# A change to a kernel

A Trainium2 kernel in Tile for eight cores. Each change is traced through the code before it is run; then its result is given, and at the end why.

## The inputs

From the reference program:

~~~python
D_MODEL = 1024
BATCH = 1
SEQ = 256
DEPTH = 2
ROPE_THETA = 10000.0
LN_EPS = 1e-5
ATT_GROUPS = ((128, 1), (512, 4), (2048, 16))
ATT_HEADS_PER_GROUP = 4
ATT_HEADS = ATT_HEADS_PER_GROUP * len(ATT_GROUPS)
ATT_HEAD_DIM = 128
ATT_BLOCK = 128
ATT_OUT = ATT_HEADS_PER_GROUP * ATT_HEAD_DIM
LRU_WIDTH = D_MODEL
LRU_BLOCKS = 16
LRU_BLOCK_DIM = LRU_WIDTH // LRU_BLOCKS
CONV_WIDTH = 4
LRU_C = 8.0
RET_HEADS = 4
RET_DK = 256
RET_DV = 256
RET_CHUNK = 128
PEER_HEADS = 8
PEER_NKEYS = 128
PEER_EXPERTS = PEER_NKEYS * PEER_NKEYS
PEER_QDIM = 256
PEER_TOPK = 16
PEER_BLOCK = 128
DEEPNORM_ALPHA = (2 * DEPTH) ** 0.25
DEEPNORM_BETA = (8 * DEPTH) ** -0.25
IN_SPLITS = (ATT_HEADS * ATT_HEAD_DIM,) * 3 + (LRU_WIDTH,) * 2 + (RET_HEADS * RET_DK, RET_HEADS * RET_DK, RET_HEADS * RET_DV, RET_HEADS * RET_DV) + (D_MODEL,) * 3
D_IN = sum(IN_SPLITS)
BR_SPLITS = (ATT_OUT, LRU_WIDTH, RET_HEADS * RET_DV)
D_BR = sum(BR_SPLITS)
~~~

The reference program's inputs, by name, type and shape, before any split over the cores:

~~~text
x: bfloat16 [1, 256, 1024]
w_in: bfloat16 [2, 1024, 13824]
conv_w: bfloat16 [2, 4, 1024]
conv_b: bfloat16 [2, 1024]
lru_wa: bfloat16 [2, 16, 64, 64]
lru_ba: bfloat16 [2, 1024]
lru_wx: bfloat16 [2, 16, 64, 64]
lru_bx: bfloat16 [2, 1024]
lru_lambda: bfloat16 [2, 1024]
w_branch: bfloat16 [2, 2560, 1024]
w_out: bfloat16 [2, 1024, 1024]
ln1_g: bfloat16 [2, 1024]
ln1_b: bfloat16 [2, 1024]
peer_wq: bfloat16 [2, 1024, 2048]
peer_k1: bfloat16 [2, 8, 128, 128]
peer_k2: bfloat16 [2, 8, 128, 128]
peer_u: bfloat16 [2, 16384, 1024]
peer_v: bfloat16 [2, 16384, 1024]
ln2_g: bfloat16 [2, 1024]
ln2_b: bfloat16 [2, 1024]
~~~

## The kernel

This version passes the check below.

~~~python
import math
import numpy as np
import ml_dtypes
import concourse.bass as bass
from concourse import mybir
from concourse.kernels.custom_comms import mesh
dt = mybir.dt
BF, F32, U32 = dt.bfloat16, dt.float32, dt.uint32
AF = mybir.ActivationFunctionType
ALU = mybir.AluOpType
AX = mybir.AxisListType
ALPHA = 4.0 ** 0.25
EPS = 1e-5
GROUPS = [list(range(8))]
ALL8 = ("core_a", "core_b", "hbm")
def input_shard_spec():
    last = (None, ALL8)
    return {
        "conv_w": (None, None, ALL8), "conv_b": last, "lru_ba": last, "lru_bx": last, "lru_lambda": last,
        "lru_wa": (None, ALL8, None, None), "lru_wx": (None, ALL8, None, None),
        "w_branch": (None, None, ALL8), "w_out": (None, ALL8, None),
        "peer_wq": (None, None, ALL8), "peer_k1": (None, ALL8, None, None), "peer_k2": (None, ALL8, None, None),
        "peer_u": (None, ALL8, None), "peer_v": (None, ALL8, None),
    }
def _consts():
    t = np.arange(256, dtype=np.float64)
    inv_a = 10000.0 ** (-np.arange(0, 128, 2) / 128.0)
    ang = inv_a[:, None] * t[None]
    CA = np.concatenate([np.cos(ang), np.cos(ang)], 0)
    SA = np.concatenate([-np.sin(ang), np.sin(ang)], 0)
    inv_r = 10000.0 ** (-np.arange(0, 256, 2) / 256.0)
    angr = inv_r[:, None] * t[None]
    CR, SR = np.cos(angr), np.sin(angr)
    rot = np.zeros((128, 128))
    rot[(np.arange(128) + 64) % 128, np.arange(128)] = 1
    out = []
    p = np.arange(128)
    for c in range(8):
        s, h = c % 2, c // 2
        own = slice(s * 128, s * 128 + 128)
        q = s * 128 + p
        k = np.arange(256)
        d = q[:, None] - k[None]
        masks = [(d >= 0) & (d <= 128), (d >= 0) & (d % 4 == 0), (d >= 0) & (d % 16 == 0)]
        m = np.concatenate([np.where(x, 0.0, -1e30) for x in masks], 1)
        lg = math.log(1.0 - 2.0 ** (-5.0 - h))
        dm = []
        for jt in range(2):
            diff = q[None, :] - (jt * 128 + p)[:, None]
            dm.append(np.where(diff >= 0, np.exp(np.maximum(diff, 0) * lg), 0.0) / 16.0)
        dm = np.concatenate(dm, 1)
        out.append(np.concatenate([
            np.eye(128), rot, np.tile(np.arange(128.0), (128, 1)), CA, SA, CA[:, own], SA[:, own], CR, SR, CR[:, own], SR[:, own],
            m, dm], 1))
    return np.stack(out).astype(ml_dtypes.bfloat16)
def kernel(tc, ins, outs):
    nc = tc.nc
    V, S, P, T = nc.vector, nc.scalar, nc.gpsimd, nc.tensor
    pid = nc.sync.partition_id()
    pid_t = T.partition_id()
    pid_v = V.partition_id()
    cn = _consts()
    ncol = cn.shape[2]
    cdram = nc.inline_tensor(cn, name="consts")
    names = [("ident", 128), ("rot", 128), ("iota", 128), ("CA", 256), ("SA", 256), ("CAo", 128), ("SAo", 128), ("CR", 256), ("SR", 256),
             ("CRo", 128), ("SRo", 128), ("mask", 768), ("dm", 256)]
    def bcast(ap, dim, n):
        ap = ap.unsqueeze(dim)
        shp = list(ap.shape)
        shp[dim] = n
        return ap.broadcast_to(shp)
    with tc.manual_schedule(engines={mybir.EngineType.Activation, mybir.EngineType.PE, mybir.EngineType.SP}), tc.sbuf_pool(name="cst", bufs=1) as cp, tc.sbuf_pool(name="w", bufs=1) as wp, \
            tc.sbuf_pool(name="act", bufs=1) as ap_, tc.sbuf_pool(name="ov", bufs=1) as ov, \
            tc.psum_pool(name="ps", bufs=6) as pp, tc.psum_pool(name="tp", bufs=2) as tp:
        def psum(shape=None, dtype=F32):
            n = 512 if dtype == F32 else 1024
            return pp.tile([128, n], dtype, name="ps")
        def tpsum(dtype=F32):
            return tp.tile([128, 512 if dtype == F32 else 1024], dtype, name="tps")
        offs = {}
        top = {"M": 0, "P": 0}
        TAGS = {"r_kc256": "l_ix", "r_ks256": "l_a2", "ot0": "l_xc", "ot1": "a_kb", "xo0": "a_sm", "xo1": "tgm", "m_g": "a_sm", "yc_all": "xtc"}
        def size(shape, dtype):
            n = 1
            for v in shape[1:]:
                n *= v
            n *= 2 if dtype == BF else 4
            return -(-n // 32) * 32
        def reserve(ph, name, nbytes):
            offs[name] = top[ph]
            top[ph] += nbytes
        for n_, b_ in (("oh2_0", 2048), ("oh1_0", 2048), ("oh2_1", 2048), ("oh1_1", 2048), ("gs0", 4096), ("p_s0", 1024), ("p_s1", 1024),
                       ("p_s2", 1024), ("p_q0", 512), ("p_q1", 512), ("p_pkT0", 768), ("p_pkT1", 768), ("gs1", 4096), ("gr0", 4096),
                       ("gr1", 4096), ("gel", 8192)):
            reserve("P", n_, b_)
        offs["xtok"] = offs["gr1"]
        MSET = {"xtc", "tgm", "m_g", "m_b0", "m_b1", "ya", "ya_all", "yb_all", "yc_all"}
        def act(shape, dtype, name, bufs=1):
            if bufs == 1:
                ph = "P" if name[:2] in ("p_", "oh") or name in offs else "M" if name[:2] in ("a_", "r_", "l_") or name in MSET or name in TAGS else None
                if ph:
                    key = TAGS.get(name, name)
                    if key not in offs:
                        reserve(ph, key, size(shape, dtype))
                    return ov.tile(shape, dtype, name=name, offset=offs[key])
            return ap_.tile(shape, dtype, name=name, bufs=bufs)
        def coll(out, in_, stream=None, **kw):
            mesh.tile_mesh_einops_device(tc, out, in_, replica_groups=GROUPS, stream=stream, **kw)
        x2 = ins["x"][:].rearrange("o (a p) d -> p (o a) d", p=128)
        xtok = act([128, 2, 1024], BF, "xtok")
        cst = cp.tile([128, ncol], BF, name="cst")
        c_ = {}
        off = 0
        for n, w in names:
            c_[n] = cst[:, off:off + w]
            off += w
        ident = c_["ident"]
        recent, depth = [], [2]
        def gate(ap):
            g = cp.tile([1, 8], ap.dtype, name="gate", bufs=4)
            nc.sync.dma_start(out=g[:], in_=ap)
        def load(out, in_, probe):
            if len(recent) >= depth[0] and len(recent) % 2 == 0:
                gate(recent[-depth[0]])
            nc.sync.dma_start(out=out, in_=in_)
            recent.append(probe)
        def load0(out, in_, probe):
            nc.sync.dma_start(out=out, in_=in_)
        def load_win(l, part):
            wv = ins["w_in"][l].rearrange("(k p) c -> p k c", p=128)
            j128 = (pid // 2) * 128
            j256 = (pid // 2) * 256
            spec = {"ak": [(j128 + 1536 + g * 512, 128) for g in range(3)], "aq": [(j128 + g * 512, 128) for g in range(3)],
                    "av": [(j128 + 3072 + g * 512, 128) for g in range(3)], "rk": [(j256 + 7680, 256)], "rq": [(j256 + 6656, 256)],
                    "rv": [(j256 + 8704, 256)], "rg": [(j256 + 9728, 256)], "lx": [(pid * 128 + 4608, 128)],
                    "lg": [(pid * 128 + 5632, 128)], "g": [(pid * 128 + 10752 + i * 1024, 128) for i in range(3)]}
            for name in part:
                tot = sum(w for _, w in spec[name])
                t = wp.tile([128, 8, tot], BF, name="w_" + name)
                o = 0
                for base, w in spec[name]:
                    dma = load if l else load0
                    for kh in ((0, 4), (4, 8)) if l else ((0, 8),):
                        dma(t[:, kh[0]:kh[1], o:o + w], wv[:, kh[0]:kh[1], bass.ds(base, w)], t[0:1, kh[0], o:o + 8])
                    o += w
                W[name] = t
        def load_post(l, part):
            for name in part:
                if name == "wo":
                    W[name] = t = wp.tile([128, 1024], BF, name=name)
                    load(t[:], ins["w_out"][l], t[0:1, 0:8])
                elif name == "wq":
                    W[name] = t = wp.tile([128, 8, 256], BF, name=name)
                    load(t[:], ins["peer_wq"][l].rearrange("(k p) c -> p k c", p=128), t[0:1, 0, 0:8])
                else:
                    if name == "wba":
                        W["wb"] = wp.tile([128, 20, 128], BF, name="wb")
                    t = W["wb"]
                    a, b = {"wba": (0, 4), "wbb": (4, 12), "wbc": (12, 20)}[name]
                    load(t[:, a:b, :], ins["w_branch"][l, a * 128:b * 128, :].rearrange("(k p) c -> p k c", p=128), t[0:1, a, 0:8])
        vt = wp.tile([128, 16, 1024], BF, name="vt")
        def load_uv(which, l, qs):
            for q in qs:
                load(vt[:, q, :], ins[which][l, q * 128:(q + 1) * 128, :], vt[0:1, q, 0:8])
        ut = wp.tile([128, 16, 8, 128], BF, name="ut")
        UT = [ut[:, e] for e in range(16)]
        def trans_u(e, eng="V", big=0):
            pt = psum(dtype=BF) if big else tpsum(BF)
            for k in range(8):
                T.transpose(pt[:, k * 128:(k + 1) * 128], vt[:, e, k * 128:(k + 1) * 128], ident)
            dst = UT[e].rearrange("p k t -> p (k t)")
            if eng == "S":
                S.copy(dst, pt[:])
            else:
                V.tensor_copy(dst, pt[:])
        W = {}
        csrc = cdram[bass.ds(pid, 1)].rearrange("o p c -> p (o c)")
        nc.sync.dma_start(out=xtok[:], in_=x2)
        nc.sync.dma_start(out=cst[:, 0:384], in_=csrc[:, 0:384])
        prow = cp.tile([80, 128], BF, name="prow")
        S.dma_start(out=prow[0:8, :], in_=ins["conv_w"][:].rearrange("l w c -> (l w) c"))
        for i, n in enumerate(["conv_b", "lru_ba", "lru_bx", "lru_lambda"]):
            S.dma_start(out=prow[8 + 2 * i:10 + 2 * i, :], in_=ins[n][:])
        for i, n in enumerate(["ln1_g", "ln1_b", "ln2_g", "ln2_b"]):
            S.dma_start(out=prow[16 + 16 * i:32 + 16 * i, :], in_=ins[n][:].rearrange("l (k c) -> (l k) c", c=128))
        load_win(0, ["lx", "lg", "ak"])
        bd = cp.tile([128, 2, 2, 128], BF, name="bd")
        P.memset(bd[:], 0.0)
        for i, n in enumerate(["lru_wa", "lru_wx"]):
            for g in range(2):
                P.dma_start(out=bd[g * 64:g * 64 + 64, :, i, g * 64:g * 64 + 64], in_=ins[n][:, g].rearrange("l i o -> i l o"))
        kraw = cp.tile([128, 2, 2, 128], BF, name="kraw")
        for i, n in enumerate(["peer_k1", "peer_k2"]):
            P.dma_start(out=kraw[:, :, i, :], in_=ins[n][:, 0].rearrange("l k c -> k l c"))
        load_win(0, ["rk"])
        nc.sync.dma_start(out=cst[:, 384:], in_=csrc[:, 384:])
        load_win(0, ["aq", "rq", "av", "rv", "rg", "g"])
        TB = 8
        one = cp.tile([128, 128], BF, name="one")
        V.memset(one[:], 1.0 / 1024)
        epst = cp.tile([128, 2], F32, name="epst")
        V.memset(epst[:, 0:1], EPS)
        V.memset(epst[:, 1:2], 1.0)
        iotaM = cp.tile([128, 128, TB], BF, name="iotaM")
        P.tensor_copy(iotaM[:], bcast(c_["iota"], 2, TB))
        iotaU = cp.tile([128, 128], U32, name="iotaU")
        P.tensor_copy(iotaU[:], c_["iota"])
        prm = cp.tile([128, 80], F32, name="prm")
        hb = cp.tile([128, 2, 4], F32, name="hb")
        spl = cp.tile([128, 2], F32, name="spl")
        kT = cp.tile([128, 2, 2, 128], BF, name="kT")
        def new_xt():
            return act([128, 2, 8, 8, 16], BF, "xT", bufs=2)
        def new_xres(h):
            return act([128, 8, 16], F32, f"xres{h}", bufs=2)
        xT = new_xt()
        for a in range(2):
            pst = psum(dtype=BF)
            for k in range(8):
                T.transpose(pst[:, k * 128:(k + 1) * 128], xtok[:, a, k * 128:(k + 1) * 128], ident)
            src = pst[:].rearrange("p (k r t) -> p r k t", k=8, r=8)
            if a:
                S.copy(xT[:, a], src)
            else:
                V.tensor_copy(xT[:, a], src)
        xres = [new_xres(0), new_xres(1)]
        def setup_params():
            pst = tpsum(BF)
            T.transpose(pst[:, 0:80], prow[:], ident[0:80, 0:80])
            V.tensor_copy(prm[:], pst[:, 0:80])
            for l in range(2):
                S.activation(spl[:, l:l + 1], prm[:, 14 + l:15 + l], AF.Softplus, scale=-1.0)
            for l in range(2):
                V.tensor_scalar(out=hb[:, l, 0:1], in0=prm[:, 10 + l:11 + l], scalar1=0.5, scalar2=None, op0=ALU.mult)
                V.tensor_scalar(out=hb[:, l, 1:2], in0=prm[:, 12 + l:13 + l], scalar1=0.5, scalar2=None, op0=ALU.mult)
                V.tensor_scalar(out=hb[:, l, 2:3], in0=spl[:, l:l + 1], scalar1=-4.0, scalar2=None, op0=ALU.mult)
                V.tensor_scalar(out=hb[:, l, 3:4], in0=spl[:, l:l + 1], scalar1=4.0, scalar2=None, op0=ALU.mult)
        def setup_rest(xT):
            for a in range(2):
                V.tensor_copy(xres[a][:], xT[:, a, bass.ds(pid_v, 1), :, :].rearrange("p o k t -> p (o k) t"))
            pst = tpsum(BF)
            for l in range(2):
                for i in range(2):
                    T.transpose(pst[:, (l * 2 + i) * 128:(l * 2 + i + 1) * 128], kraw[:, l, i, :], ident)
            S.copy(kT[:].rearrange("p a b c -> p (a b c)"), pst[:, 0:512])
        def lnset():
            S.preload_act_table_set("natural_log_exp_and_others")
        def rs_send(h, psA, psB):
            yp = act([128, 8, 8, 16], BF, f"yp{h}")
            ypv = yp[:].rearrange("p s k t -> p k s t")
            S.copy(ypv[:, 0:4], psA[:].rearrange("p (k s t) -> p k s t", k=4, s=8))
            vB = psB[:].rearrange("p (k s t) -> p k s t", k=4, s=8)
            S.copy(ypv[:, 4:6], vB[:, 0:2])
            V.tensor_copy(ypv[:, 6:8], vB[:, 2:4])
            yr = act([128, 8, 128], BF, f"yr{h}")
            coll(yr[:], yp[:].rearrange("p s k t -> p s (k t)"), stream=f"s{h}", rearrange="R p S f -> S p R f")
            return yr, yp
        class Norm:
            def __init__(m, l, n, res):
                m.l, m.n, m.res = l, n, res
                m.yr, m.yp, m.ps, m.y, m.yb, m.st, m.d, m.xb, m.new = ({} for _ in range(9))
            def sum(m, h):
                m.ps[h] = tpsum()
                for r in range(8):
                    T.matmul(m.ps[h][:, 0:128], lhsT=ident, rhs=m.yr[h][:, r, :], start=r == 0, stop=r == 7)
            def mk_y(m, h):
                m.y[h] = y = act([128, 8, 16], F32, f"y{h}")
                m.yb[h] = yb = act([128, 2, 8, 16], BF, f"lnyb{h}")
                yv = m.ps[h][:, 0:128].rearrange("p (k t) -> p k t", k=8)
                V.scalar_tensor_tensor(out=yb[:, 0], in0=m.res[h][:], scalar=ALPHA, in1=yv, op0=ALU.mult, op1=ALU.add)
                S.activation(yb[:, 1], yb[:, 0], AF.Square)
                V.scalar_tensor_tensor(out=y[:], in0=m.res[h][:], scalar=ALPHA, in1=yv, op0=ALU.mult, op1=ALU.add)
            def mm(m, h):
                ps = tpsum()
                for k in range(8):
                    T.matmul(ps[:, 0:32], lhsT=one[:], rhs=m.yb[h][:, :, k, :], start=k == 0, stop=k == 7)
                m.ps[h] = ps
            def stats(m, h):
                ps = m.ps[h]
                m.st[h] = st = act([128, 4, 16], F32, f"lnst{h}")
                V.tensor_copy(st[:, 0, :], ps[:, 0:16])
                V.tensor_tensor(out=st[:, 1, :], in0=st[:, 0, :], in1=st[:, 0, :], op=ALU.mult)
                V.tensor_tensor(out=st[:, 2, :], in0=ps[:, 16:32], in1=st[:, 1, :], op=ALU.subtract)
                V.tensor_scalar(out=st[:, 2, :], in0=st[:, 2, :], scalar1=0.0, scalar2=EPS, op0=ALU.max, op1=ALU.add)
                S.activation(st[:, 3, :], st[:, 2, :], AF.Ln)
                S.activation(st[:, 3, :], st[:, 3, :], AF.Exp, scale=-0.5)
            def norm(m, h):
                n, l, st = m.n, m.l, m.st[h]
                g = bcast(prm[:, 16 + n * 16 + l * 8:24 + n * 16 + l * 8], 2, 16)
                b = bcast(prm[:, 32 + n * 16 + l * 8:40 + n * 16 + l * 8], 2, 16)
                m.d[h] = d = act([128, 8, 16], F32, f"lnd{h}")
                V.tensor_tensor(out=d[:], in0=m.y[h][:], in1=bcast(st[:, 0, :], 1, 8), op=ALU.subtract)
                V.tensor_tensor(out=d[:], in0=d[:], in1=g, op=ALU.mult)
                V.tensor_tensor(out=d[:], in0=d[:], in1=bcast(st[:, 3, :], 1, 8), op=ALU.mult)
                m.xb[h] = xb = act([128, 8, 16], BF, f"lnxb{h}")
                V.tensor_tensor(out=xb[:], in0=d[:], in1=b, op=ALU.add)
            def residual(m, h):
                n, l = m.n, m.l
                m.new[h] = new_xres(h)
                V.tensor_tensor(out=m.new[h][:], in0=m.d[h][:], in1=bcast(prm[:, 32 + n * 16 + l * 8:40 + n * 16 + l * 8], 2, 16), op=ALU.add)
        def ag_x(xTn, h, xb):
            coll(xTn[:, h].rearrange("p r k t -> p r (k t)"), xb[:].rearrange("p k t -> p (k t)"), stream=f"s{h}", repeat="R p f -> S p R f")
        def xrhs(xT, h, k):
            return xT[:, :, :, k, :].rearrange("p h r t -> p (h r) t") if h == 2 else xT[:, h, :, k, :]
        def tok(h):
            return slice(0, 256) if h == 2 else slice(h * 128, h * 128 + 128)
        def projT(out, w, col, xT, h):
            for k in range(8):
                T.matmul(out, lhsT=w[:, k, col:col + 128], rhs=xrhs(xT, h, k), start=k == 0, stop=k == 7)
        def xown_rhs(xT, k):
            return xT[:, bass.ds(pid_t % 2, 1), :, k, :].rearrange("p o r t -> p (o r) t")
        def xown_ap(xtc, k):
            return xtc[:, bass.ds(pid_t % 2, 1), k, :].rearrange("p o t -> p (o t)")
        class Mix:
            def __init__(m, l, xT):
                m.l, m.xT = l, xT
                m.lxp = act([128, 259], F32, "l_xp")
                m.xc = act([128, 256], F32, "l_xc")
                m.xcb = act([128, 256], BF, "l_xcb")
                m.kb = act([128, 3, 256], BF, "a_kb")
                m.kt1 = act([128, 3, 256], BF, "a_kt1")
                m.kt2 = act([128, 3, 256], BF, "a_kt2")
                m.kr = act([128, 3, 256], BF, "a_kr")
                m.rkb = act([128, 2, 256], BF, "r_kb")
                m.rkr = act([128, 2, 256], BF, "r_ko")
                m.av = act([128, 2, 384], BF, "a_v")
                m.rv = act([128, 2, 256], BF, "r_v")
                V.memset(m.lxp[:, 0:3], 0.0)
                m.xtc = act([128, 2, 8, 128], BF, "xtc")
            def xcopy(m, h):
                V.tensor_copy(m.xtc[:, h].rearrange("p k (r t) -> p r k t", r=8), m.xT[:, h])
            def lx(m, h):
                ps = psum()
                sl = tok(h)
                n = sl.stop - sl.start
                projT(ps[:, 0:n], W["lx"], 0, m.xT, h)
                S.copy(m.lxp[:, 3 + sl.start:3 + sl.stop], ps[:, 0:n])
            def conv(m, h):
                l, sl = m.l, tok(h)
                cw = lambda w: prm[:, l * 4 + w:l * 4 + w + 1]
                V.tensor_scalar(out=m.xc[:, sl], in0=m.lxp[:, sl.start:sl.stop], scalar1=cw(0), scalar2=prm[:, 8 + l:9 + l], op0=ALU.mult, op1=ALU.add)
                for w in range(1, 4):
                    V.scalar_tensor_tensor(out=m.xc[:, sl], in0=m.lxp[:, sl.start + w:sl.stop + w], scalar=cw(w), in1=m.xc[:, sl], op0=ALU.mult, op1=ALU.add)
                V.tensor_copy(m.xcb[:, sl], m.xc[:, sl])
            def ak(m, h):
                sl = tok(h)
                n = sl.stop - sl.start
                for g0, ng in (((0, 2), (2, 1)) if h == 2 else ((0, 3),)):
                    ps = psum()
                    for g in range(ng):
                        projT(ps[:, g * n:(g + 1) * n], W["ak"], (g0 + g) * 128, m.xT, h)
                    (V.tensor_copy if h == 1 else S.copy)(m.kb[:, g0:g0 + ng, sl], ps[:, 0:ng * n].rearrange("p (g t) -> p g t", g=ng))
            def ak_rope(m, h):
                sl = tok(h)
                n = sl.stop - sl.start
                V.tensor_tensor(out=m.kt1[:, :, sl], in0=m.kb[:, :, sl], in1=bcast(c_["CA"][:, sl], 1, 3), op=ALU.mult)
                for g0, ng in (((0, 2), (2, 1)) if h == 2 else ((0, 3),)):
                    ps = psum()
                    T.matmul(ps[:, 0:ng * n], lhsT=c_["rot"], rhs=m.kb[:, g0:g0 + ng, sl], start=True, stop=True)
                    V.tensor_tensor(out=m.kt2[:, g0:g0 + ng, sl], in0=ps[:, 0:ng * n].rearrange("p (g t) -> p g t", g=ng), in1=bcast(c_["SA"][:, sl], 1, ng), op=ALU.mult)
                V.tensor_tensor(out=m.kr[:, :, sl], in0=m.kt1[:, :, sl], in1=m.kt2[:, :, sl], op=ALU.add)
            def rk(m, h):
                sl = tok(h)
                n = sl.stop - sl.start
                ps = psum()
                for u in range(2):
                    projT(ps[:, u * n:(u + 1) * n], W["rk"], u * 128, m.xT, h)
                S.copy(m.rkb[:, :, sl], ps[:, 0:2 * n].rearrange("p (u t) -> p u t", u=2))
            def rope2(m, o, src, c, s, nm):
                n = list(c.shape)[1]
                a = act([128, 2, n], BF, f"{nm}c{n}")
                b = act([128, 2, n], BF, f"{nm}s{n}")
                V.tensor_tensor(out=a[:], in0=src, in1=bcast(c, 1, 2), op=ALU.mult)
                V.tensor_tensor(out=b[:], in0=src, in1=bcast(s, 1, 2), op=ALU.mult)
                V.tensor_tensor(out=o[:, 0, :], in0=a[:, 0, :], in1=b[:, 1, :], op=ALU.subtract)
                V.tensor_tensor(out=o[:, 1, :], in0=b[:, 0, :], in1=a[:, 1, :], op=ALU.add)
            def rk_rope(m, h):
                sl = tok(h)
                m.rope2(m.rkr[:, :, sl], m.rkb[:, :, sl], c_["CR"][:, sl], c_["SR"][:, sl], "r_k")
            def vals(m, h):
                ps = psum()
                for k in range(8):
                    T.matmul(ps[:, 0:384], lhsT=m.xtc[:, h, k, :], rhs=W["av"][:, k, :], start=k == 0, stop=k == 7)
                S.copy(m.av[:, h, :], ps[:, 0:384])
            def rvals(m, h):
                ps = psum()
                for k in range(8):
                    T.matmul(ps[:, 0:256], lhsT=m.xtc[:, h, k, :], rhs=W["rv"][:, k, :], start=k == 0, stop=k == 7)
                S.copy(m.rv[:, h, :], ps[:, 0:256])
            def gproj(m):
                m.psr = psum()
                for i in range(2):
                    T.matmul(m.psr[:, i * 256:(i + 1) * 256], lhsT=bd[:, m.l, i, :], rhs=m.xcb[:], start=True, stop=True)
            def gates(m):
                hbl = lambda i: hb[:, m.l, i:i + 1]
                m.th = act([128, 2, 256], F32, "l_th")
                for i in range(2):
                    S.activation(m.th[:, i, :], m.psr[:, i * 256:(i + 1) * 256], AF.Tanh, scale=0.5, bias=hbl(i))
                m.tn = act([128, 256], F32, "l_tn")
                S.activation(m.tn[:], m.th[:, 0, :], AF.Tanh, scale=hbl(3), bias=hbl(3))
            def la_(m):
                hbl = lambda i: hb[:, m.l, i:i + 1]
                m.la = act([128, 256], F32, "l_a")
                S.activation(m.la[:], m.th[:, 0, :], AF.Exp, scale=hbl(2), bias=hbl(2))
            def aq(m):
                m.qb = act([128, 3, 128], BF, "a_qb")
                m.psq = psum()
                for g in range(3):
                    for k in range(8):
                        T.matmul(m.psq[:, g * 128:(g + 1) * 128], lhsT=W["aq"][:, k, g * 128:(g + 1) * 128], rhs=xown_rhs(m.xT, k), start=k == 0, stop=k == 7)
                S.copy(m.qb[:].rearrange("p g t -> p (g t)"), m.psq[:, 0:384])
            def aq_rope(m):
                qt1 = act([128, 3, 128], BF, "a_qt1")
                qt2 = act([128, 3, 128], BF, "a_qt2")
                m.qr = act([128, 3, 128], BF, "a_qr")
                ps = psum()
                T.matmul(ps[:, 0:384], lhsT=c_["rot"], rhs=m.qb[:].rearrange("p g t -> p (g t)"), start=True, stop=True)
                V.tensor_tensor(out=qt1[:], in0=m.qb[:], in1=bcast(c_["CAo"], 1, 3), op=ALU.mult)
                V.tensor_tensor(out=qt2[:], in0=ps[:, 0:384].rearrange("p (g t) -> p g t", g=3), in1=bcast(c_["SAo"], 1, 3), op=ALU.mult)
                V.tensor_tensor(out=m.qr[:], in0=qt1[:], in1=qt2[:], op=ALU.add)
            def rq(m):
                m.rqb = act([128, 2, 128], BF, "r_qb")
                ps = psum()
                for u in range(2):
                    for k in range(8):
                        T.matmul(ps[:, u * 128:(u + 1) * 128], lhsT=W["rq"][:, k, u * 128:(u + 1) * 128], rhs=xown_rhs(m.xT, k), start=k == 0, stop=k == 7)
                S.copy(m.rqb[:].rearrange("p u t -> p (u t)"), ps[:, 0:256])
            def rq_rope(m):
                m.rqr = act([128, 2, 128], BF, "r_qo")
                m.rope2(m.rqr, m.rqb[:], c_["CRo"], c_["SRo"], "r_q")
            def mask(m):
                m.pss = [psum(), psum()]
                T.matmul(m.pss[0][:], lhsT=ident, rhs=c_["mask"][:, 0:512], start=True, stop=False)
                T.matmul(m.pss[1][:, 0:256], lhsT=ident, rhs=c_["mask"][:, 512:768], start=True, stop=False)
            def scores(m):
                pss = m.pss
                for g in range(3):
                    T.matmul(pss[g // 2][:, (g % 2) * 256:(g % 2 + 1) * 256], lhsT=m.qr[:, g, :], rhs=m.kr[:, g, :], start=False, stop=g > 0)
            def smax(m):
                m.mx = mx = act([128, 8], F32, "a_mx")
                V.reduce_max(out=mx[:, 0:1], in_=m.pss[0][:], axis=AX.X)
                V.reduce_max(out=mx[:, 1:2], in_=m.pss[1][:, 0:256], axis=AX.X)
                sc = 128.0 ** -0.5
                V.tensor_scalar(out=mx[:, 2:3], in0=mx[:, 0:1], scalar1=mx[:, 1:2], scalar2=-sc, op0=ALU.max, op1=ALU.mult)
                m.pb = act([128, 768], BF, "a_p")
                S.activation(m.pb[:, 0:512], m.pss[0][:], AF.Exp, bias=mx[:, 2:3], scale=sc, accum_out=mx[:, 3:4])
                S.activation(m.pb[:, 512:768], m.pss[1][:, 0:256], AF.Exp, bias=mx[:, 2:3], scale=sc, accum_out=mx[:, 4:5])
            def pnorm(m):
                mx = m.mx
                V.tensor_tensor(out=mx[:, 5:6], in0=mx[:, 3:4], in1=mx[:, 4:5], op=ALU.add)
                V.reciprocal(mx[:, 6:7], mx[:, 5:6])
                V.tensor_scalar(out=m.pb[:], in0=m.pb[:], scalar1=mx[:, 6:7], scalar2=None, op0=ALU.mult)
            def recur1(m):
                m.a2 = a2 = act([128, 256], F32, "l_a2")
                V.tensor_tensor(out=a2[:], in0=m.la[:], in1=m.la[:], op=ALU.mult)
                V.scalar_tensor_tensor(out=a2[:], in0=a2[:], scalar=1.0, in1=m.tn[:], op0=ALU.add, op1=ALU.mult)
                V.tensor_scalar(out=a2[:], in0=a2[:], scalar1=1e-18, scalar2=None, op0=ALU.max)
                m.sq = act([128, 256], F32, "l_sq")
                S.activation(m.sq[:], a2[:], AF.Ln)
                S.activation(m.sq[:], m.sq[:], AF.Exp, scale=0.5)
                m.ix = act([128, 256], F32, "l_ix")
                V.scalar_tensor_tensor(out=m.ix[:], in0=m.th[:, 1, :], scalar=1.0, in1=m.xc[:], op0=ALU.add, op1=ALU.mult)
            def recur2(m):
                V.scalar_tensor_tensor(out=m.ix[:], in0=m.ix[:], scalar=0.5, in1=m.sq[:], op0=ALU.mult, op1=ALU.mult)
                m.hh = act([128, 256], F32, "l_h")
                V.tensor_tensor_scan(out=m.hh[:], data0=m.la[:], data1=m.ix[:], initial=0.0, op0=ALU.mult, op1=ALU.add)
            def rscores(m):
                ps = psum()
                for jt in range(2):
                    for u in range(2):
                        T.matmul(ps[:, jt * 128:(jt + 1) * 128], lhsT=m.rkr[:, u, jt * 128:(jt + 1) * 128], rhs=m.rqr[:, u, :], start=u == 0, stop=u == 1)
                m.rp = act([128, 256], BF, "r_p")
                V.tensor_tensor(out=m.rp[:], in0=ps[:, 0:256], in1=c_["dm"], op=ALU.mult)
            def attn_t(m):
                pst = psum(dtype=BF)
                for i in range(6):
                    T.transpose(pst[:, i * 128:(i + 1) * 128], m.pb[:, i * 128:(i + 1) * 128], ident)
                m.pT = act([128, 768], BF, "a_pT")
                V.tensor_copy(m.pT[:], pst[:, 0:768])
            def attn_o(m):
                psy = psum()
                for i in range(6):
                    g, kt = i // 2, i % 2
                    T.matmul(psy[:, 0:128], lhsT=m.av[:, kt, g * 128:(g + 1) * 128], rhs=m.pT[:, i * 128:(i + 1) * 128], start=i == 0, stop=i == 5)
                ya = m.ya_s = act([128, 128], BF, "ya")
                V.tensor_copy(ya[:], psy[:, 0:128])
                m.ya_all = act([128, 8, 128], BF, "ya_all")
                coll(m.ya_all[:], ya[:], stream="s0", repeat="R p f -> S p R f")
            def rgate(m):
                m.psg = psum()
                for k in range(8):
                    T.matmul(m.psg[:, 0:256], lhsT=xown_ap(m.xtc, k), rhs=W["rg"][:, k, :], start=k == 0, stop=k == 7)
            def ret_o(m):
                m.pso = pso = psum()
                for jt in range(2):
                    T.matmul(pso[:, 0:256], lhsT=m.rp[:, jt * 128:(jt + 1) * 128], rhs=m.rv[:, jt, :], start=jt == 0, stop=jt == 1)
                bst = act([128, 6], F32, "r_bst")
                V.bn_stats(bst[:], pso[:, 0:256])
                m.mv = mv = act([128, 4], F32, "r_mv")
                V.bn_aggr(mv[:, 0:2], bst[:])
                S.activation(mv[:, 2:3], mv[:, 1:2], AF.Ln, bias=epst[:, 0:1])
                S.activation(mv[:, 3:4], mv[:, 2:3], AF.Exp, scale=-0.5)
            def ret_z(m):
                m.zr = act([128, 256], F32, "r_z")
                V.tensor_scalar(out=m.zr[:], in0=m.pso[:, 0:256], scalar1=m.mv[:, 0:1], scalar2=m.mv[:, 3:4], op0=ALU.subtract, op1=ALU.mult)
            def silu(m):
                thg = act([128, 256], F32, "r_thg")
                S.activation(thg[:], m.psg[:, 0:256], AF.Exp, scale=-1.0)
                S.activation(thg[:], thg[:], AF.Ln, bias=epst[:, 1:2])
                S.activation(thg[:], thg[:], AF.Exp, scale=-1.0)
                V.tensor_tensor(out=thg[:], in0=thg[:], in1=m.psg[:, 0:256], op=ALU.mult)
                m.thg = thg
            def ycm(m):
                m.yc = act([128, 256], BF, "r_yc")
                V.tensor_tensor(out=m.yc[:], in0=m.zr[:], in1=m.thg[:], op=ALU.mult)
            def send_c(m):
                pst = psum(dtype=BF)
                for u in range(2):
                    T.transpose(pst[:, u * 128:(u + 1) * 128], m.yc[:, u * 128:(u + 1) * 128], ident)
                ycT = m.yc_s = act([128, 256], BF, "r_ycT")
                V.tensor_copy(ycT[:], pst[:, 0:256])
                m.yc_all = act([128, 8, 256], BF, "yc_all")
                coll(m.yc_all[:], ycT[:], stream="s2", repeat="R p f -> S p R f")
            def lgproj(m, h):
                m.gb = getattr(m, "gb", {})
                m.gb[h] = psum()
                projT(m.gb[h][:, 0:128], W["lg"], 0, m.xT, h)
            def mgproj(m, h):
                for i in range(3):
                    projT(m.gb[h][:, (i + 1) * 128:(i + 2) * 128], W["g"], i * 128, m.xT, h)
            def lgelu(m):
                m.gl = act([128, 256], F32, "l_gl")
                for h in range(2):
                    S.activation(m.gl[:, tok(h)], m.gb[h][:, 0:128], AF.Gelu)
            def lgate(m):
                yb = m.yb_s = act([128, 256], BF, "l_yb")
                V.tensor_tensor(out=yb[:], in0=m.hh[:], in1=m.gl[:], op=ALU.mult)
                m.yb_all = act([128, 8, 256], BF, "yb_all")
                coll(m.yb_all[:], yb[:], stream="s1", repeat="R p f -> S p R f")
            def mgate(m, h):
                if h == 0:
                    m.tg = act([128, 2, 3, 128], F32, "tgm")
                S.activation(m.tg[:, h], m.gb[h][:, 128:512].rearrange("p (i t) -> p i t", i=3), AF.Exp, scale=-1.0)
            def mgl(m, h):
                S.activation(m.tg[:, h], m.tg[:, h], AF.Ln, bias=epst[:, 1:2])
                S.activation(m.tg[:, h], m.tg[:, h], AF.Exp, scale=-1.0)
            def merge_a(m):
                m.psm = [psum(), psum()]
                for h in range(2):
                    for j in range(4):
                        T.matmul(m.psm[h][:, 0:128], lhsT=W["wb"][:, j, :], rhs=m.ya_all[:, 2 * j + h, :], start=j == 0, stop=j == 3)
            def merge_b(m):
                for h in range(2):
                    for j in range(8):
                        T.matmul(m.psm[h][:, 128:256], lhsT=W["wb"][:, 4 + j, :], rhs=m.yb_all[:, j, h * 128:(h + 1) * 128], start=j == 0, stop=j == 7)
                m.mg = act([128, 3, 256], F32, "m_g")
                for h in range(2):
                    sl = slice(h * 128, h * 128 + 128)
                    V.tensor_tensor(out=m.mg[:, 0:2, sl], in0=m.tg[:, h, 0:2], in1=m.psm[h][:, 0:256].rearrange("p (i t) -> p i t", i=2), op=ALU.mult)
                V.tensor_tensor(out=m.mg[:, 0, :], in0=m.mg[:, 0, :], in1=m.mg[:, 1, :], op=ALU.add)
            def merge_c(m, hh):
                wb = W["wb"]
                sl = slice(hh * 128, hh * 128 + 128)
                for j in range(8):
                    h, u = j // 2, j % 2
                    T.matmul(m.psm[hh][:, 256:384], lhsT=wb[:, 12 + j, :], rhs=m.yc_all[:, 2 * h + hh, u * 128:(u + 1) * 128], start=j == 0, stop=j == 7)
                V.tensor_tensor(out=m.mg[:, 2, sl], in0=m.tg[:, hh, 2], in1=m.psm[hh][:, 256:384], op=ALU.mult)
                m.mb = getattr(m, "mb", {})
                m.mb[hh] = mb = act([128, 128], BF, f"m_b{hh}")
                V.tensor_tensor(out=mb[:], in0=m.mg[:, 0, sl], in1=m.mg[:, 2, sl], op=ALU.add)
            def wout(m, h):
                mb = m.mb[h]
                pA, pB = psum(), psum()
                for k in range(8):
                    T.matmul((pA if k < 4 else pB)[:, (k % 4) * 128:(k % 4 + 1) * 128], lhsT=W["wo"][:, k * 128:(k + 1) * 128], rhs=mb[:], start=True, stop=True)
                return rs_send(h, pA, pB)
        RECT = ((0, 1, 16), (1, 3, 8), (4, 12, 3))
        NC = sum(na * nb for _, na, nb in RECT)
        class Peer:
            def __init__(m, l, x1):
                m.l, m.x1 = l, x1
                m.gel = act([128, 2, 16, 128], BF, "gel")
                m.pps = {}
                m.pr, m.gs, m.gr = [None, None], [None, None], [None, None]
                m.pk, m.scs, m.qT, m.oo, m.py = {}, {}, {}, {}, {}
            def q(m, h):
                ps = tpsum()
                for u in range(2):
                    projT(ps[:, u * 128:(u + 1) * 128], W["wq"], u * 128, m.x1, h)
                m.qT[h] = act([128, 2, 128], BF, f"p_q{h}")
                S.copy(m.qT[h][:].rearrange("p u t -> p (u t)"), ps[:, 0:256])
            def sc(m, h):
                ps = tpsum()
                for u in range(2):
                    T.matmul(ps[:, u * 128:(u + 1) * 128], lhsT=m.qT[h][:, u, :], rhs=kT[:, m.l, u, :], start=True, stop=True)
                m.scs[h] = act([128, 2, 128], F32, f"p_s{h}")
                V.scalar_tensor_tensor(out=m.scs[h][:].bitcast(U32), in0=ps[:, 0:256].rearrange("p (r k) -> p r k", r=2).bitcast(U32), scalar=0xFFFFFF80,
                                       in1=bcast(iotaU[:], 1, 2), op0=ALU.bitwise_and, op1=ALU.bitwise_or)
            def pre(m, b, h):
                if b not in m.pps:
                    m.pps[b] = psum()
                sl = tok(h)
                for i in range(2):
                    projT(m.pps[b][:, i * 256 + sl.start:i * 256 + sl.stop], UT[b * 2 + i], 0, m.x1, h)
            def gelu(m, b):
                S.activation(m.gel[:, :, b * 2:b * 2 + 2, :].rearrange("p h e t -> p e h t"), m.pps[b][:].rearrange("p (e h t) -> p e h t", e=2, h=2), AF.Gelu)
            def route(m, h):
                scs = m.scs[h]
                sc2 = act([128, 2, 128], F32, "p_s2")
                v16 = act([128, 2, 16], F32, "p_v")
                i16 = act([128, 2, 16], U32, "p_i")
                vs = act([128, 2, 16], F32, "p_vs")
                cand = act([128, NC], F32, "p_c")
                cand2 = act([128, NC], F32, "p_c2")
                idt = act([128, NC], U32, "p_id")
                cv = act([128, 16], F32, "p_cv")
                cvt = act([128, 16], F32, "p_cvt")
                ab = act([128, 2, 16], U32, "p_ab")
                m.pk[h] = pk = act([128, 3, 16], BF, f"p_pk{h}")
                sm4 = act([128, 4], F32, "p_sm")
                ge = act([128, 16], F32, "p_g")
                for u in range(2):
                    V.max(v16[:, u, 0:8], scs[:, u, :])
                for u in range(2):
                    V.match_replace(out=sc2[:, u, :], in_to_replace=v16[:, u, 0:8], in_values=scs[:, u, :], imm_value=-3e38)
                for u in range(2):
                    V.max(v16[:, u, 8:16], sc2[:, u, :])
                V.tensor_scalar(out=i16[:, 0, :], in0=v16[:, 0, :].bitcast(U32), scalar1=127, scalar2=7, op0=ALU.bitwise_and, op1=ALU.logical_shift_left)
                V.tensor_scalar(out=vs[:, 0, :], in0=v16[:, 0, :], scalar1=v16[:, 0, 0:1], scalar2=-1.0, op0=ALU.subtract, op1=ALU.add)
                V.tensor_scalar(out=i16[:, 1, :], in0=v16[:, 1, :].bitcast(U32), scalar1=127, scalar2=None, op0=ALU.bitwise_and)
                V.tensor_scalar(out=vs[:, 1, :], in0=v16[:, 1, :], scalar1=v16[:, 1, 0:1], scalar2=None, op0=ALU.subtract)
                for t, src, op in ((idt, i16, ALU.bitwise_or), (cand, vs, ALU.add)):
                    off = 0
                    for a0, na, nb in RECT:
                        V.tensor_tensor(out=t[:, off:off + na * nb].rearrange("p (a b) -> p a b", a=na), in0=bcast(src[:, 0, a0:a0 + na], 2, nb),
                                        in1=bcast(src[:, 1, 0:nb], 1, na), op=op)
                        off += na * nb
                V.scalar_tensor_tensor(out=cand[:].bitcast(U32), in0=cand[:].bitcast(U32), scalar=0xFFFFC000, in1=idt[:],
                                       op0=ALU.bitwise_and, op1=ALU.bitwise_or)
                V.max(cv[:, 0:8], cand[:])
                V.match_replace(out=cand2[:], in_to_replace=cv[:, 0:8], in_values=cand[:], imm_value=-3e38)
                V.max(cv[:, 8:16], cand2[:])
                V.tensor_scalar(out=cvt[:].bitcast(U32), in0=cv[:].bitcast(U32), scalar1=0xFFFFC000, scalar2=None, op0=ALU.bitwise_and)
                S.activation(ge[:], cvt[:], AF.Exp, bias=epst[:, 1:2], accum_out=sm4[:, 1:2])
                V.tensor_scalar(out=ab[:, 0, :], in0=cv[:].bitcast(U32), scalar1=0x3FFF, scalar2=7, op0=ALU.bitwise_and, op1=ALU.logical_shift_right)
                V.tensor_scalar(out=ab[:, 1, :], in0=cv[:].bitcast(U32), scalar1=127, scalar2=None, op0=ALU.bitwise_and)
                V.tensor_copy(pk[:, 0:2, :], ab[:])
                V.reciprocal(sm4[:, 2:3], sm4[:, 1:2])
                V.tensor_scalar(out=pk[:, 2, :], in0=ge[:], scalar1=sm4[:, 2:3], scalar2=None, op0=ALU.mult)
            def send_r(m, h):
                pkT = act([16, 3, 128], BF, f"p_pkT{h}")
                pst = tpsum(BF)
                for f in range(3):
                    T.transpose(pst[0:16, f * 128:(f + 1) * 128], m.pk[h][:, f, :], ident)
                S.copy(pkT[:].rearrange("p f t -> p (f t)"), pst[0:16, 0:384])
                m.pr[h] = act([128, 3, 16], BF, f"p_all{h}")
                coll(m.pr[h][:], pkT[:], stream=f"s{h}", rearrange="R k f (S t) -> S (R k) f t")
            def build(m, h, tb):
                pr = m.pr[h]
                if m.gs[h] is None:
                    m.gs[h] = act([128, 8, 16, 16], BF, f"gs{h}")
                tsl = slice(tb * TB, (tb + 1) * TB)
                o2 = act([128, 128, TB], BF, f"oh2_{tb}")
                o1 = act([128, 128, TB], BF, f"oh1_{tb}")
                V.tensor_tensor(out=o2[:], in0=iotaM[:], in1=bcast(pr[:, 1, tsl], 1, 128), op=ALU.is_equal)
                V.tensor_tensor(out=o1[:], in0=iotaM[:], in1=bcast(pr[:, 0, tsl], 1, 128), op=ALU.is_equal)
                V.tensor_tensor(out=o1[:], in0=o1[:], in1=bcast(pr[:, 2, tsl], 1, 128), op=ALU.mult)
                m.oo[h, tb] = (o1, o2)
            def build_mm(m, h, tb):
                o1, o2 = m.oo[h, tb]
                gsv = m.gs[h][:].rearrange("p s i t -> p (s i) t")
                for q in range(TB // 4):
                    ps = tpsum()
                    for i in range(4):
                        tl = q * 4 + i
                        T.matmul(ps[:, i * 128:(i + 1) * 128], lhsT=o2[:, :, tl], rhs=o1[:, :, tl], start=True, stop=True)
                    S.copy(gsv[:, :, tb * TB + q * 4:tb * TB + q * 4 + 4], ps[:].rearrange("p (t i) -> p i t", t=4))
            def send_g(m, h):
                gs = m.gs[h]
                m.gr[h] = act([128, 8, 16, 16], BF, f"gr{h}")
                coll(m.gr[h][:].rearrange("p r i t -> p r (i t)"), gs[:].rearrange("p s i t -> p s (i t)"), stream=f"s{h}", rearrange="R p S f -> S p R f")
            def gating(m, h, e4):
                gv = m.gel[:, h, e4 * 4:e4 * 4 + 4, :].rearrange("p e (r t) -> p e r t", r=8)
                V.tensor_tensor(out=gv, in0=gv, in1=m.gr[h][:, :, e4 * 4:e4 * 4 + 4, :].rearrange("p r e t -> p e r t"), op=ALU.mult)
            def vmm(m, h, es):
                if es[0] == 0:
                    m.py[h] = (psum(), psum())
                last = es[-1] == 15
                for e, d in [(e, d) for q in range(2) for e in es for d in range(q * 4, q * 4 + 4)] if last else [(e, d) for e in es for d in range(8)]:
                    T.matmul(m.py[h][d // 4][:, (d % 4) * 128:(d % 4 + 1) * 128], lhsT=vt[:, e, d * 128:(d + 1) * 128], rhs=m.gel[:, h, e, :],
                             start=e == 0 and d % 4 == 0, stop=e == 15 and d % 4 == 3)
        order = (
            "0.lx.2 0.params 0.gset 0.conv.2 0.lgproj.0 0.lgproj.1 0.lgelu 0.ak.2 0.gproj 0.gates 0.rk.2 0.ak_rope.2 0.lnset 0.la_ 0.rk_rope.2 0.xcopy.0 "
            "0.xcopy.1 0.depth.5 0.post.wba 0.aq 0.aq_rope 0.mask 0.rq 0.scores 0.smax 0.rq_rope 0.vals.1 0.pnorm 0.rscores 0.vals.0 0.recur1 0.rvals.0 "
            "0.rvals.1 0.attn_t 0.ret_o 0.attn_o 0.gate.ya 0.post.wbb 0.rgate 0.silu 0.mgproj.0 0.recur2 0.ret_z 0.lgate 0.gate.yb 0.ycm 0.post.wbc "
            "0.mgate.0 0.mgl.0 0.mgproj.1 0.send_c 0.mgate.1 0.mgl.1 0.gate.yc 0.post.wo 0.merge_a 0.post.wq 0.u.0 0.u.1 0.u.2 0.merge_b 0.merge_c.0 "
            "0.merge_c.1 0.wout.0 0.wout.1 0.rest 0.gate.yp.0.1 0.u.3 0.u.4 0.u.5 0.u.6 0.tr.0.S 0.sum.0.0 0.mk_y.0.0 0.sum.0.1 0.mm.0.0 0.mk_y.0.1 "
            "0.stats.0.0 0.mm.0.1 0.stats.0.1 0.norm.0.0 0.send_x.0.0 0.norm.0.1 0.send_x.0.1 0.tr.1.S 0.tr.2.S 0.u.15 0.gate.xb.0.1 0.u.8 0.tr.3.V 0.u.7 "
            "0.u.9 0.u.10 0.u.11 0.u.12 0.u.13 0.u.14 0.tr.4.S 0.peer 0.q.0 0.sc.0 0.q.1 0.sc.1 0.residual.0.0 0.residual.0.1 1.win.ak 1.win.rk 0.tr.5.S "
            "0.pre.0.2 0.tr.6.S 0.route.0 0.tr.7.V 0.send_r.0 0.v.1 0.pre.1.2 0.route.1 0.tr.8.S 0.tr.9.V 0.build.0.0 0.send_r.1 0.tr.10.S 0.tr.11.S "
            "0.pre.2.2 0.build.0.1 0.build_mm.0.0 0.v.2 0.v.3 0.v.4 0.tr.12.S 0.tr.13.S 0.pre.3.2 0.build_mm.0.1 0.send_g.0 0.build.1.0 0.build.1.1 "
            "0.tr.14.S 0.tr.15.S 0.v.0 0.v.5 0.v.6 0.v.7 0.v.8 0.v.9 0.v.10 1.win.lx 0.v.11 0.v.12 0.v.13 0.v.14 0.v.15 0.pre.4.2 0.gelu.0 0.pre.5.2 "
            "0.build_mm.1.0 0.gelu.1 0.build_mm.1.1 0.send_g.1 0.gelu.2 0.pre.6.2 0.gelu.3 0.pre.7.2 0.gelu.4 0.gelu.5 0.gelu.6 1.win.rv 1.win.aq "
            "0.gelu.7 1.win.av 1.win.rq 0.lnset 0.gating.0.0 0.gating.0.3 0.gating.0.2 0.gate.gs.1 1.win.lg 0.gating.0.1 1.win.g 0.vmm.0.0.12 "
            "0.vmm.0.12.16 0.gating.1.1 0.gating.1.0 0.gating.1.3 0.rs.0 0.gating.1.2 0.vmm.1.0.5 0.sum.2.0 0.mk_y.2.0 0.vmm.1.5.6 0.mm.2.0 0.stats.2.0 "
            "0.norm.2.0 0.vmm.1.6.12 0.vmm.1.12.16 0.send_x.2.0 0.rs.1 0.residual.2.0 1.win.rg 1.u.0 1.u.1 1.mix 0.gate.xb.2.0 1.lx.0 1.rk.0 "
            "0.gate.yp.2.1 1.ak.0 1.xcopy.0 1.u.3 1.u.4 1.u.5 1.u.2 0.sum.2.1 0.mk_y.2.1 0.mm.2.1 0.stats.2.1 0.gset 1.u.10 0.norm.2.1 0.gate.xb.2.1 "
            "1.u.6 1.u.7 0.send_x.2.1 0.residual.2.1 1.u.8 1.u.9 1.u.11 1.u.12 1.u.13 1.u.14 1.u.15 1.post.wba 1.post.wbb 1.post.wbc 1.post.wo 1.post.wq "
            "1.conv.0 1.vals.0 1.rvals.0 1.ak_rope.0 1.rk_rope.0 1.lgproj.0 1.lx.1 1.conv.1 1.ak.1 1.lgproj.1 1.ak_rope.1 1.lgelu 1.gproj 1.gates 1.aq "
            "1.lnset 1.rq 1.xcopy.1 1.aq_rope 1.mask 1.rk.1 1.scores 1.smax 1.la_ 1.rvals.1 1.vals.1 1.rq_rope 1.rk_rope.1 1.rscores 1.pnorm 1.rgate "
            "1.attn_t 1.recur1 1.ret_o 1.attn_o 1.ret_z 1.recur2 1.lgate 1.silu 1.mgproj.0 1.ycm 1.mgate.0 1.mgl.0 1.mgproj.1 1.send_c 1.mgate.1 1.mgl.1 "
            "1.merge_a 1.merge_b 1.tr.0.V.1 1.tr.1.V.1 1.tr.2.S.1 1.merge_c.0 1.merge_c.1 1.wout.0 1.wout.1 1.tr.3.S.1 1.tr.4.S.1 1.sum.0.0 1.sum.0.1 "
            "1.mk_y.0.0 1.mk_y.0.1 1.mm.0.0 1.stats.0.0 1.mm.0.1 1.stats.0.1 1.norm.0.0 1.send_x.0.0 1.norm.0.1 1.send_x.0.1 1.tr.7.S.1 1.tr.5.S.1 "
            "1.tr.6.S.1 1.tr.8.V.1 1.tr.9.S.1 1.peer 1.q.0 1.sc.0 1.q.1 1.sc.1 1.residual.0.0 1.residual.0.1 1.tr.10.S.1 1.tr.11.S.1 1.pre.0.2 "
            "1.tr.12.V.1 1.route.0 1.tr.13.V.1 1.tr.14.S.1 1.send_r.0 1.tr.15.S.1 1.v.0 1.v.1 1.v.2 1.v.3 1.v.4 1.v.5 1.v.6 1.v.7 1.v.8 1.v.9 1.v.10 "
            "1.v.11 1.v.12 1.v.13 1.v.14 1.pre.1.2 1.route.1 1.send_r.1 1.v.15 1.pre.2.2 1.build.0.0 1.build.0.1 1.gelu.0 1.pre.3.2 1.build_mm.0.0 "
            "1.pre.4.2 1.gelu.2 1.build_mm.0.1 1.gelu.1 1.send_g.0 1.build.1.0 1.build.1.1 1.pre.5.2 1.gelu.3 1.pre.6.2 1.pre.7.2 1.gelu.5 1.build_mm.1.0 "
            "1.build_mm.1.1 1.gelu.4 1.gelu.6 1.send_g.1 1.gelu.7 1.lnset 1.gating.0.0 1.gating.0.1 1.gating.0.2 1.gating.0.3 1.vmm.0.0.12 1.vmm.0.12.16 "
            "1.rs.0 1.gating.1.0 1.gating.1.1 1.gating.1.2 1.gating.1.3 1.vmm.1.0.5 1.sum.2.0 1.mk_y.2.0 1.vmm.1.5.6 1.mm.2.0 1.stats.2.0 1.norm.2.0 "
            "1.vmm.1.6.12 1.vmm.1.12.16 1.rs.1 1.out.0 1.sum.2.1 1.mk_y.2.1 1.mm.2.1 1.stats.2.1 1.norm.2.1 1.out.1 ")
        mixs, pes, norms = {0: Mix(0, xT)}, {}, {0: {}, 1: {}}
        norms[0][0] = Norm(0, 0, xres)
        xts = {}
        def warm(n):
            ps = tpsum()
            for _ in range(n):
                T.matmul(ps[:, 0:128], lhsT=ident, rhs=ident, start=True, stop=True)
        def new_mix(l):
            mixs[l] = Mix(l, xts[l - 1, 2])
        def new_peer(l):
            pes[l] = Peer(l, xts[l, 0])
        def set_depth(d):
            depth[0] = d
        def rs2(l, h):
            if 2 not in norms[l]:
                norms[l][2] = Norm(l, 2, norms[l][0].new)
            norms[l][2].yr[h], norms[l][2].yp[h] = rs_send(h, *pes[l].py[h])
        def send_x(l, n, h):
            if (l, n) not in xts:
                xts[l, n] = new_xt()
            ag_x(xts[l, n], h, norms[l][n].xb[h])
        def norm_for(l, n):
            if n not in norms[l]:
                norms[l][n] = Norm(l, n, norms[l - 1][2].new)
            return norms[l][n]
        def out_a(h, xb):
            pst = tpsum(BF)
            for k in range(8):
                T.transpose(pst[0:16, k * 128:(k + 1) * 128], xb[:, k, :], ident)
            xo = act([16, 1024], BF, f"xo{h}")
            S.copy(xo[:, 0:512], pst[0:16, 0:512])
            V.tensor_copy(xo[:, 512:1024], pst[0:16, 512:1024])
            ot = act([128, 1024], BF, f"ot{h}")
            coll(ot[:], xo[:], stream=f"s{h}", repeat="R t f -> S (R t) f")
            nc.sync.dma_start(out=outs[0][0, h * 128:(h + 1) * 128, :], in_=ot[:])
        def do(step):
            l, name, *a = step.split(".")
            l = int(l)
            raw, a = a, [int(v) if v.isdigit() else v for v in a]
            if name in ("mgl", "ycm", "lgelu", "la_", "lx", "conv", "ak", "ak_rope", "rk", "rk_rope", "xcopy", "gproj", "gates", "aq", "aq_rope", "mask", "rq", "rq_rope",
                        "scores", "smax", "rscores", "vals", "rvals", "pnorm", "recur1", "recur2", "attn_t", "attn_o", "ret_o", "ret_z",
                        "rgate", "lgproj", "lgate", "mgproj", "silu", "send_c", "mgate", "merge_a", "merge_b", "merge_c"):
                getattr(mixs[l], name)(*a)
            elif name in ("q", "sc", "pre", "gelu", "route", "send_r", "build", "build_mm", "send_g", "gating"):
                getattr(pes[l], name)(*a)
            elif name == "vmm":
                pes[l].vmm(a[0], range(a[1], a[2]))
            elif name in ("sum", "mk_y", "mm", "stats", "norm", "residual"):
                getattr(norm_for(l, a[0]), name)(a[1])
            elif name == "send_x":
                send_x(l, *a)
            elif name == "wout":
                nm = norm_for(l, 0)
                nm.yr[a[0]], nm.yp[a[0]] = mixs[l].wout(a[0])
            elif name == "rs":
                rs2(l, a[0])
            elif name == "mix":
                new_mix(l)
            elif name == "peer":
                new_peer(l)
            elif name == "tr":
                trans_u(*a)
            elif name == "gset":
                S.preload_act_table_set("gelu_and_others")
            elif name == "lnset":
                lnset()
            elif name == "warm":
                warm(a[0])
            elif name == "params":
                setup_params()
            elif name == "rest":
                setup_rest(mixs[0].xT)
            elif name == "win":
                load_win(l, a)
            elif name == "post":
                load_post(l, a)
            elif name == "u":
                load_uv("peer_u", l, a)
            elif name == "v":
                load_uv("peer_v", l, a)
            elif name == "depth":
                set_depth(a[0])
            elif name == "gate":
                what, a = a[0], a[1:]
                if what in ("ya", "yb", "yc"):
                    t = getattr(mixs[l], what + "_s")[0:1, 0:8]
                elif what == "yp":
                    t = norms[l][a[0]].yp[a[1]][0:1, 0, 0, 0:8]
                elif what == "xb":
                    t = norms[l][a[0]].xb[a[1]][0:1, 0, 0:8]
                elif what == "pk":
                    t = pes[l].pk[a[0]][0:1, 0, 0:8]
                else:
                    t = pes[l].gs[a[0]][0:1, 0, 0, 0:8]
                gate(t)
            elif name == "out":
                out_a(a[0], norms[l][2].xb[a[0]])
            else:
                raise ValueError(step)
        import builtins as _b
        _b.MARKS = []
        for step in order.split():
            _b.MARKS.append((step, nc.get_next_instruction_name()))
            do(step)
~~~

## The check

Each version is built for the chip and then run in the instruction-level simulator with its race detector on. The run must end, and the outputs must be finite and agree with the reference within bounds. A version can fail by a data race, a semaphore race, a deadlock, NaN or inf, wrong values, a read of memory that it has not written, or a refusal by the build. The simulator fills memory that was never written with NaN and refuses most reads of bytes that still belong to an earlier tile. Tile gives a tile its slot at its first write; tiles of one tag take their slots in the order in which the code first writes them, while other ready work may be reordered; a deadlock over slots is found when the kernel is built. The race detector takes semaphore waits and drains, with what follows from them, as order. Queue order serves between TensorE's matmuls and transposes, except in the row-tile case below; on another engine it does not order a compute instruction's write after an earlier compute instruction's read, whatever the distance. It also counts as data races, when nothing orders them, two engines on one PSUM bank and 32-partition quadrant, reads included; two matmuls from different row tiles of one tiling mode into one bank and quadrant; and two Pool instructions in which different Q7 cores both read or both write the same 16 partitions, the cores being counted from each operand's start partition. A wait on an engine's compute instruction covers its earlier compute instructions. Most reads of SBUF or PSUM bytes last written under another tensor's name are refused, padding included.

## Change 1, to the kernel above

~~~diff
--- before.py
+++ after.py
@@ -714,8 +714,8 @@
             "1.tr.6.S.1 1.tr.8.V.1 1.tr.9.S.1 1.peer 1.q.0 1.sc.0 1.q.1 1.sc.1 1.residual.0.0 1.residual.0.1 1.tr.10.S.1 1.tr.11.S.1 1.pre.0.2 "
             "1.tr.12.V.1 1.route.0 1.tr.13.V.1 1.tr.14.S.1 1.send_r.0 1.tr.15.S.1 1.v.0 1.v.1 1.v.2 1.v.3 1.v.4 1.v.5 1.v.6 1.v.7 1.v.8 1.v.9 1.v.10 "
             "1.v.11 1.v.12 1.v.13 1.v.14 1.pre.1.2 1.route.1 1.send_r.1 1.v.15 1.pre.2.2 1.build.0.0 1.build.0.1 1.gelu.0 1.pre.3.2 1.build_mm.0.0 "
-            "1.pre.4.2 1.gelu.2 1.build_mm.0.1 1.gelu.1 1.send_g.0 1.build.1.0 1.build.1.1 1.pre.5.2 1.gelu.3 1.pre.6.2 1.pre.7.2 1.gelu.5 1.build_mm.1.0 "
-            "1.build_mm.1.1 1.gelu.4 1.gelu.6 1.send_g.1 1.gelu.7 1.lnset 1.gating.0.0 1.gating.0.1 1.gating.0.2 1.gating.0.3 1.vmm.0.0.12 1.vmm.0.12.16 "
+            "1.pre.4.2 1.gelu.2 1.build_mm.0.1 1.gelu.1 1.send_g.0 1.build.1.0 1.build.1.1 1.pre.5.2 1.gelu.3 1.pre.6.2 1.pre.7.2 1.gelu.5 1.build_mm.1.1 "
+            "1.gelu.4 1.gelu.6 1.send_g.1 1.gelu.7 1.lnset 1.gating.0.0 1.gating.0.1 1.gating.0.2 1.build_mm.1.0 1.gating.0.3 1.vmm.0.0.12 1.vmm.0.12.16 "
             "1.rs.0 1.gating.1.0 1.gating.1.1 1.gating.1.2 1.gating.1.3 1.vmm.1.0.5 1.sum.2.0 1.mk_y.2.0 1.vmm.1.5.6 1.mm.2.0 1.stats.2.0 1.norm.2.0 "
             "1.vmm.1.6.12 1.vmm.1.12.16 1.rs.1 1.out.0 1.sum.2.1 1.mk_y.2.1 1.mm.2.1 1.stats.2.1 1.norm.2.1 1.out.1 ")
         mixs, pes, norms = {0: Mix(0, xT)}, {}, {0: {}, 1: {}}
~~~

### Trace

1. One hunk, in the `order` string of layer 1. `1.build_mm.1.0` leaves its place after `1.gelu.5` and before `1.build_mm.1.1`, and lands between `1.gating.0.2` and `1.gating.0.3`. It now follows `1.send_g.1`. Touched: `gs1` columns t 0..7, two `tps` tiles, the `oh1_0`/`oh2_0` reads, and the input of the collective on stream `s1`.

2. What `build_mm(1, 0)` writes. `gsv = gs[h]` viewed `p (s i) t`, with t of size 16. For tb=0, TB=8: q=0 writes t 0..3, q=1 writes t 4..7. `build_mm(1,1)` writes t 8..11 and 12..15. So before the change all 16 t of `gs1` are written before `send_g.1`; after it only t 8..15 are.

3. What `send_g(1)` reads: `coll(m.gr[h]..., gs[:].rearrange("p s i t -> p s (i t)"), ...)`. It takes the whole of `gs`, all 16 t for every s and i. Tile's dependencies follow trace order, so the read depends on the `build_mm.1.1` copies only; the later `build_mm.1.0` writes become writes after this read.

4. Question: is `gs1` allocated and does t 0..7 hold anything at that moment? `m.gs[h]` is set in `build` by `act([128, 8, 16, 16], BF, "gs1")`, a new tile per Peer object. Its name is in `offs`, so it goes to `ov.tile(..., offset=offs["gs1"])`. `pes[1]` is a new Peer with `m.gs = [None, None]`, so layer 1's `gs1` is a new tile at the same offset as layer 0's. Bytes t 0..7 were last written by layer 0's `gs1` tile, or by another tile overlapping that offset.

5. Which tile overlaps: phase P and phase M both start at 0 in the same `ov` pool. P offsets: oh 8192, gs0 to 12288, p_s0..2 to 15360, p_q to 16384, p_pkT to 17920, gs1 17920..22016. Layer 1's Mix tiles in M (`l_xp` 1056, `l_xc` 1024, `l_xcb` 512, `a_kb`.. 1536 each for four, and so on) run over these offsets between the layers. Their first sizes: 1056+1024+512+6144=8736, `r_kb` 1024, `r_ko` 1024, `a_v` 1536, `r_v` 1024 reach 13344, `xtc` 4096 reaches 17440. The next reservations, by trace order, such as `l_th` 2048, cross 17920. So the bytes of `gs1` were last written under Mix names in layer 1 (`l_th` is written by `gates`), not under this `gs1`.

6. Does the tile at its first write clear or claim them? `gs1`'s first write is now the `S.copy` of `build_mm.1.1`, t 8..15. The new tile takes over the byte range; nothing writes t 0..7. No memset of `gs` is printed. The stride in t is 2 bytes, so each 32-byte (s,i) row has its first 16 bytes not written by this tile and its last 16 written.

7. The read itself: the send of `gs1` reads those first 16 bytes on all 128 (s,i) rows. The check refuses most reads of bytes last written under another tensor's name. This holds on every schedule: the copies of `build_mm.1.0` come later on Activation, which is manually scheduled, and are ordered after the collective's read. Were the bytes accepted, `gr1` would carry stale halves into `gating.1.*` and give wrong values; that comes second.

8. Remaining places. Deadlock: the `tps` tag has 2 slots; the moved `build_mm` takes two in turn, each released by its `S.copy`. PE order: matmuls of `build_mm.1.0` sit before `vmm.0.0`; ACT copies follow `lnset`. `gating` is on V and waits on `gr0` from stream s0, not on this step. The copies wait on the collective s1's read of `gs1`, which waits on `build_mm.1.1` and peers running the same order. No cycle in the printed lines.

9. `oh1_0`/`oh2_0` for `build(1,0)`: written by `1.build.1.0` before, under `m.oo[1,0]`. The next user of these offsets in layer 1 is the out phase: `ot0` maps to `l_xc`, at offset 1056, inside `oh2_0`, first written in `out.0`, well after the moved step. `xo0` is at `a_sm`, also after. That closes.

10. Weighing: `send_g.1` reading `gs1` with half its bytes unwritten by that tile is certain and met at the read, before wrong values could reach an output. The forecast is a refused read of memory that still holds another tile's data.

Verdict before the run: it reads memory that it has not written, or goes out of bounds (chance of passing: 2 in 100).

### Result

The version read memory that it had not written, or went out of bounds.

~~~text
concourse.bass_interp.WorkerFailure: Worker process crashed during simulation: 6 (exit code 1), 8 (exit code 1)
Worker 6 raised RuntimeError: Attempt to read data for sbuf tensor gs1_3413 (id: 350) accessed memory that's potentially conflicting with
- l_gl_2359 (line 105, id: 247)
~~~

## Trying a fix

Step 7 found it: `send_g.1` reads t 0..7 of `gs1_3413` unwritten. Step 5's overlap recounts as `l_gl_2359`, not `l_th`: it covers 17440..18464, `gs1` starts at 17920. The repair must place `1.send_g.1` after `1.build_mm.1.0`, whose new place the change wanted.

~~~diff
--- before.py
+++ after.py
@@ -716,5 +716,5 @@
             "1.v.11 1.v.12 1.v.13 1.v.14 1.pre.1.2 1.route.1 1.send_r.1 1.v.15 1.pre.2.2 1.build.0.0 1.build.0.1 1.gelu.0 1.pre.3.2 1.build_mm.0.0 "
             "1.pre.4.2 1.gelu.2 1.build_mm.0.1 1.gelu.1 1.send_g.0 1.build.1.0 1.build.1.1 1.pre.5.2 1.gelu.3 1.pre.6.2 1.pre.7.2 1.gelu.5 1.build_mm.1.1 "
-            "1.gelu.4 1.gelu.6 1.send_g.1 1.gelu.7 1.lnset 1.gating.0.0 1.gating.0.1 1.gating.0.2 1.build_mm.1.0 1.gating.0.3 1.vmm.0.0.12 1.vmm.0.12.16 "
+            "1.gelu.4 1.gelu.6 1.gelu.7 1.lnset 1.gating.0.0 1.gating.0.1 1.gating.0.2 1.build_mm.1.0 1.send_g.1 1.gating.0.3 1.vmm.0.0.12 1.vmm.0.12.16 "
             "1.rs.0 1.gating.1.0 1.gating.1.1 1.gating.1.2 1.gating.1.3 1.vmm.1.0.5 1.sum.2.0 1.mk_y.2.0 1.vmm.1.5.6 1.mm.2.0 1.stats.2.0 1.norm.2.0 "
             "1.vmm.1.6.12 1.vmm.1.12.16 1.rs.1 1.out.0 1.sum.2.1 1.mk_y.2.1 1.mm.2.1 1.stats.2.1 1.norm.2.1 1.out.1 ")
~~~

All 16 t of `gs1` are copied before the send, so no old byte is read. `gr1` is first used by `gating.1.0`, still later, and `send_g.1` still precedes `rs.0` and `rs.1`. The two `tps` tiles are freed by copies that wait on matmuls of ready one-hots. The copies behind `lnset` need no other table. The remaining risk is an unseen ordering of the collectives, which seems small. Chance of passing: 93 in 100.

The patched version passed the check.

The run confirms that a send placed after all 16 t of `gs1` are written meets no fault that the check sees; it was not on a chip. The patch cures and keeps `1.build_mm.1.0` late. It gives up issuing the exchange on `s1` before `1.gelu.7`, `1.lnset` and three `gating.0` steps. By the code, `1.build_mm.1.0` anywhere after `1.build.1.0`, which sets `m.oo[1, 0]`, and before the old `1.send_g.1` would also serve, undoing most of the change. The words "not `l_th`" before the patch go too far: `l_th` lies under `gs1` as well as `l_gl`, and the message names only `l_gl`.

## Why change 1 failed

The deciding rule is the check's: most reads of bytes last written under another tensor's name are refused. Before the change, both `build_mm` steps of half 1 stood ahead of `1.send_g.1`, so the whole tile had been written under its own name.

By the code a chip would be harmed too (not run): the send would carry stale bytes into `gr1`, and `1.gating.1.*` would multiply by them.

The trace in hindsight. The forecast of the trace was right, and by the real cause. Steps 2, 3 and 6 decided it: t 0..7 unwritten while the send reads all 16.

Step 5 is false in "such as `l_th` 2048, cross 17920": `0.lgelu` precedes `0.gates`, so `l_gl` is reserved first and crosses; `l_th` is 18464..20512, wholly inside `gs1`. The conclusion stands, since both are Mix names.

The result settles step 4's open alternative: the last writer was another tile, not layer 0's `gs1`. Step 7's wrong values were never reached (not run). Step 8's lack of a cycle over slots was tested by the build, which the failing order passed; the rest of it was not tested in the failing order; the patched version ran to the end with the send after the moved step.

To carry over. When a step that fills part of a tile is moved past a step that sends the whole tile, list which indices each remaining writer covers before the send, and find whose bytes lie under the rest.
